# Two-layer token-mixing backbone with modulated norms, feed-forward blocks and four mixers

A Trainium2 kernel in Tile, and a series of changes to it. Each change is traced through the code, then its result is given.

The kernel keeps the activations in eight SBUF tiles `X[d]` and runs, per layer, a feed-forward block, a mixing stage with an output projection, and a second feed-forward block. `w_load`, `w_conv` and `w_next` stream the weights in the order of `wlist`: a DMA into `raw`, then a rounded `whi` on ScalarE and the remainder `wlo` on VectorE, and `mm3` adds three products per contraction block in PSUM. Normalised inputs are split the same way into `hh{d}` and `hl{d}` tiles of 512 columns, two halves of `S = 256`; in the last layer the second feed-forward block works on 256 columns only. In `gates`, `pg` collects the eight blocks in four 32-row groups, `gg` is its SBUF copy, and the `pz` matmul applies `wg` across the partitions. Dependencies between reads and writes order the engines, and a tile waits for a free slot of its tag before its first write.

## The inputs

The reference program's inputs, by name, type and shape:

~~~text
x: float32 [1, 256, 1024]
c: float32 [1, 1024]
ctx: float32 [1, 256, 1024]
c_ctx: float32 [1024]
w_mod: float32 [2, 1024, 9216]
b_mod: float32 [2, 9216]
ffn1_w1: float32 [2, 1024, 2816]
ffn1_w3: float32 [2, 1024, 2816]
ffn1_w2: float32 [2, 2816, 1024]
w_in: float32 [2, 1024, 2336]
na_q_norm: float32 [2, 64]
na_k_norm: float32 [2, 64]
na_rpb: float32 [2, 4, 15, 31]
gla_w_gate_f: float32 [2, 16, 128]
gla_b_gate_f: float32 [2, 128]
gla_w_gate_b: float32 [2, 16, 128]
gla_b_gate_b: float32 [2, 128]
gla_norm: float32 [2, 64]
gqa_q_norm: float32 [2, 64]
gqa_k_norm: float32 [2, 64]
w_out: float32 [2, 1024, 1024]
ffn2_w1: float32 [2, 1024, 2816]
ffn2_w3: float32 [2, 1024, 2816]
ffn2_w2: float32 [2, 2816, 1024]
~~~

## The kernel

This version passes the check below. Parts that the changes do not touch are left out, as marked.

~~~python
from contextlib import ExitStack, nullcontext
import concourse.bass as bass
import concourse.tile as tile
from concourse import mybir
from concourse._compat import with_exitstack
F32 = mybir.dt.float32
F32R = mybir.dt.float32r
U8 = mybir.dt.uint8
AF = mybir.ActivationFunctionType
ALU = mybir.AluOpType
AX = mybir.AxisListType
PSUM = bass.MemoryType.PSUM
P = 128
D = 1024
KD = 8
S = 256
T = 512
NF = 22
FA = 12
EPS = 1e-6
LEVELS = (64, 32, 16, 8, 4, 2, 1)
LEAD = 2
LAGS = {3: ((6, 6), (4, 4)), 6: ((6, 6), (4, 4)), 0: ((6, 6), (4, 4))}
SPLIT = 2
SPLITO = 2
SKIP = 4
PR = 50
POOLD = ((1, 3, 5, 7), (1, 3, 5, 7))
QB = 2
AHEAD = {3: (1, 1), 6: (0, 2), 0: (0, 2)}
HLD = (2, 6)
FK = (0, 2, 4, 6, 1, 3, 5, 7)
BANKS = {"M": 3, "A": 2, "B": 3}
TAGS = ("MBB", "MBB")
SHIFT = "pp"
PRT = ("sq", 2)
PTB = 2
WB = 4
BB = 10
ORDER = "GNQRFf"
RATES = ((1.5, 1, 0.75), (1.5, 1.4, 0.5))
C_ID, C_COS, C_SIN, C_GM, C_BO, C_NM = 0, 128, 192, 256, 512, 516
C_N = 772
F_L, F_S = 0, 512
F_N = 768
V_NAQ, V_NAK, V_BF, V_BB = 0, 1, 2, 3
R_GQ, R_GK, R_GN, R_N = 0, 256, 384, 640
def bc(ap, n):
    return bass.AP(tensor=ap.tensor, offset=ap.offset, ap=[list(x) for x in ap.ap] + [[0, n]])
def bhead(ap, n):
    a = [list(x) for x in ap.ap]
    return bass.AP(tensor=ap.tensor, offset=ap.offset, ap=a[:2] + [[0, n]] + a[2:])
def bmid(ap, n):
    a = [list(x) for x in ap.ap]
    return bass.AP(tensor=ap.tensor, offset=ap.offset, ap=a[:-1] + [[0, n]] + a[-1:])
@with_exitstack
def tile_backbone(ctx: ExitStack, tc: tile.TileContext, a: dict, out: bass.AP):
    nc = tc.nc
    cp = ctx.enter_context(tc.tile_pool(name="const", bufs=1))
    wp = ctx.enter_context(tc.tile_pool(name="weights", bufs=1))
    xp = ctx.enter_context(tc.tile_pool(name="stream", bufs=1))
    sp = ctx.enter_context(tc.tile_pool(name="small", bufs=8))
    mm = ctx.enter_context(tc.tile_pool(name="mm", bufs=1, space=PSUM))
    def bank(tag, name):
        return mm.tile([P, 512], F32, tag=tag, name=name, bufs=BANKS[tag])
    def mmt(name):
        return bank("M", name)
    def small(n, name):
        return sp.tile([P, n], F32, tag=name, name=name, bufs=2 if name[0] in "de" else 8)
    cin = cp.tile([P, KD, 32], F32, name="cin")
    nc.scalar.dma_start(out=cin, in_=a["cin"])
    cst = cp.tile([P, C_N], F32, name="cst")
    nc.scalar.dma_start(out=cst[:, 0:128], in_=a["cst"][:, 0:128])
    bmod = cp.tile([P, 2, 72], F32, name="bmod")
# ... lines 75 to 79 left out
    X = [xp.tile([P, T], F32, name=f"X{d}") for d in range(KD)]
    lvl = cp.tile([P, len(LEVELS) - 2, 32], U8, name="lvl")
    vec = cp.tile([P, 2, 4], F32, name="vec")
    def load_x(d):
        nc.sync.dma_start(out=X[d], in_=a["xin"][:, d])
    def load_rest(pool):
        nc.sync.dma_start(out=cst[:, 128:], in_=a["cst"][:, 128:])
        nc.sync.dma_start(out=vec, in_=a["vec"])
        nc.vector.tensor_scalar(out=vec[:, :, V_NAQ], in0=vec[:, :, V_NAQ], scalar1=-0.125, scalar2=None, op0=ALU.mult)
        t = pool.tile([P, T], F32, tag="sl", name="lvlf", bufs=2)
        n = (len(LEVELS) - 2) * 32
        nc.sync.dma_start(out=t[:, :n], in_=a["lvl"])
        nc.vector.tensor_copy(lvl.rearrange("p a b -> p (a b)"), t[:, :n])
    ident = cst[:, C_ID:C_ID + 128]
    ones = cp.tile([P, 128], F32, name="ones")
    nc.gpsimd.memset(ones, 1.0)
    mhalf = cp.tile([P, 8], F32, name="mhalf")
# ... lines 97 to 99 left out
    mods = [cp.tile([P, 72, 2], F32, name=f"mod{l}") for l in range(2)]
    def mods_load(q, pool, tiles):
        for k in range(KD):
            tag, n = ("wmod", 3) if q == 3 and k % 2 else (("gh", FA) if (q * KD + k) % 2 else ("gl", FA))
            if q < 3:
                raw = pool.tile([P, T], F32R, tag=tag, name="wfirst", bufs=FA).bitcast(F32)
            else:
                if k % 2 == 0:
                    raw2 = pool.tile([P, 2, 512], F32, tag="mprod" if k == 0 else "wmod", name="wfirst", bufs=2 if k == 0 else 3)
# ... lines 109 to 114 left out
    def mods_product(ps, k, tile_):
        for j in range(4):
            nc.tensor.matmul(ps[32 * j:32 * j + 32, :P], sc[:, k, :], tile_[:, j * P:(j + 1) * P],
                             start=(k == 0), stop=(k == KD - 1))
    def mods_first(q, tiles, pool, ps=None):
# ... lines 120 to 123 left out
        with tc.high_priority(offset=PR):
            sb = pool.tile([P, T], F32, tag="g", name="modsb", bufs=2)
# ... lines 126 to 131 left out
    def mod_module(l, m, pool, crow, behind):
        acc = pool.tile([P, 2, KD], F32, tag="macc", name="macc", bufs=2)
        for i in range(KD):
            raw = pool.tile([P, D], F32, tag="wmod", name="wmod", bufs=3)
            nc.sync.dma_start(out=raw, in_=a["wmodt"][l, m, i])
            for s in range(2):
                prod = pool.tile([P, D], F32, tag="mprod", name="mprod", bufs=2)
# ... lines 139 to 146 left out
        yield
    def mcol(l, m, d, s):
        return mods[l][:, 8 * m + d, s:s + 1]
    wlist = []
    def ffn_units(l, f):
        w1, w3, w2 = a[f"f{f}w1"], a[f"f{f}w3"], a[f"f{f}w2"]
        for f0, f1 in ((0, FA), (FA, NF)):
            for t in range(f0, f1):
                wlist.append((w1[l, t], KD, 128))
                wlist.append((w3[l, t], KD, 128))
            h = (f1 - f0) // 2
            for m in range(KD):
                for p in range(2):
                    wlist.append((w2[l, m, :, f0 + p * h:f0 + p * h + h, :], h, 128))
    for l in range(2):
        ffn_units(l, 1)
        for u in ORDER:
            if u == "G":
                for t in range(2):
                    wlist.append((a["wgv"][l, t], 4, 256))
                wlist.append((a["wgqk"][l, 0], KD, 128))
                wlist.append((a["wgate"][l], KD, 32))
                wlist.append((a["wgqk"][l, 1], KD, 128))
            elif u in "RNQF":
                name, n = {"F": ("wfou", 2), "R": ("wgr", 2), "N": ("wna", 6), "Q": ("wgqa", 4)}[u]
                for t in range(n):
                    wlist.append((a[name][l, t], 4, 256))
        for m in range(KD):
            wlist.append((a["wout"][l, m], KD, 128))
        ffn_units(l, 2)
    ready = []
    pos = [0]
    wlo = [None]
    loaded = []
    lead = [LEAD]
    ltail = [LEAD]
    def w_load():
        if pos[0] < len(wlist):
            src, k, n = wlist[pos[0]]
            pos[0] += 1
            raw = wp.tile([P, 1024], F32, tag="raw", name="raw", bufs=3)
            nc.sync.dma_start(out=raw[:, :k * n], in_=src)
            loaded.append((raw, k, n))
    def w_conv(pool=None, after=None):
        if not loaded:
            w_load()
        if not loaded:
            return
        raw, k, n = loaded.pop(0)
        tp, nb = (wp, 4) if pool is None else (pool, 1)
        hi = tp.tile([P, 1024], F32R, tag="whi", name="whi", bufs=nb)
        nc.scalar.copy(hi[:, :k * n], raw[:, :k * n])
        lo = tp.tile([P, 1024], F32R, tag="wlo", name="wlo", bufs=nb)
        with tc.issue_after(after) if after is not None else nullcontext():
            wlo[0] = nc.vector.tensor_tensor(out=lo[:, :k * n], in0=raw[:, :k * n], in1=hi[:, :k * n].bitcast(F32), op=ALU.subtract).ins
        ready.append((hi[:, :k * n].rearrange("p (k n) -> p k n", k=k),
                      lo[:, :k * n].rearrange("p (k n) -> p k n", k=k),
                      raw[:, :k * n].rearrange("p (k n) -> p k n", k=k)))
    def w_fill(after=None):
        while len(ready) < lead[0] + 1 and (loaded or pos[0] < len(wlist)):
            w_conv(after=after)
    def w_next():
        w_fill()
        while len(ready) + len(loaded) < LEAD + 1 and pos[0] < len(wlist):
            w_load()
        return ready.pop(0)
    def split_tiles(d):
        return (xp.tile([P, T], F32R, tag=f"hh{d}", name=f"hh{d}"),
                xp.tile([P, T], F32R, tag=f"hl{d}", name=f"hl{d}"))
    hooks = []
    gate = [None, False]
    def after_products(n, fn):
        if n:
            hooks.append([n, fn])
        else:
            fn()
    def product(parts, ps, first, last):
        for i, (w, x) in enumerate(parts):
            pinned = gate[0] is not None and (gate[1] or (first and i == 0))
            gate[1] = False
            with tc.issue_after(gate[0]) if pinned else nullcontext():
                nc.tensor.matmul(ps, w, x, start=first and i == 0, stop=last and i == len(parts) - 1)
        for e in list(hooks):
            e[0] -= 1
            if e[0] == 0:
                hooks.remove(e)
                e[1]()
    def mm3(ps, w, k, xh, xl, first, last):
        wh, wl = w[:2]
        product(((wh[:, k, :], xh), (wh[:, k, :], xl), (wl[:, k, :], xh)), ps, first, last)
    def norm_square(st, pool, d, s0, s1, eng=nc.gpsimd):
        c = slice(s0 * S, s1 * S)
        if d == 0:
            st["ss"] = pool.tile([P, T], F32, tag="ss", name="ss", bufs=1)
            nc.scalar.activation(st["ss"][:, c], X[d][:, c], AF.Square)
            return
        if d < KD - 1 or "last" not in st:
            sq = pool.tile([P, T], F32, tag="sq", name="sq", bufs=2)
            if d == KD - 1:
                st["last"] = sq
        else:
            sq = st["last"]
        nc.scalar.activation(sq[:, c], X[d][:, c], AF.Square)
        merge = d < KD - 1 or bool(st.get("merge"))
        if merge:
            (nc.vector if d == KD - 1 else eng).tensor_tensor(out=st["ss"][:, c], in0=st["ss"][:, c], in1=sq[:, c], op=ALU.add)
        if d == KD - 1:
            for s in range(s0, s1):
                after_products(st["lag"][s] if st.get("lag") else 0, lambda s=s: norm_stat(st, s))
    def norm_stat(st, s):
        with tc.high_priority(offset=PR):
            pb = bank("B", "pb")
            pin = tc.keep_in_program_order if st.get("lag") else None
            for t in range(2):
                c = slice(s * S + t * P, s * S + (t + 1) * P)
                o = pb[:, S + t:S + t + 1]
                i = nc.tensor.matmul(o, st["ss"][:, c], ones[:, 0:1], start=True, stop=bool(st.get("merge")))
                if not st.get("merge"):
                    nc.tensor.matmul(o, st["last"][:, c], ones[:, 0:1], start=False, stop=True)
                if pin is not None and t == 0:
                    pin(i)
            if pin:
                gate[:] = [i.ins, True]
            ms = small(2, "ms")
            nc.vector.tensor_scalar(out=ms, in0=pb[:, S:S + 2], scalar1=1.0 / D, scalar2=EPS, op0=ALU.mult, op1=ALU.add)
            rs = small(2, "rs")
            st["pow"] = nc.gpsimd.tensor_tensor(out=rs, in0=ms, in1=mhalf[:, :2], op=ALU.pow).ins
        st["pb", s] = pb
        after_products(st["lag2"][s] if st.get("lag") else 0, lambda: norm_bcast(st, s, pb, rs))
    def norm_bcast(st, s, pb, rs):
        with tc.high_priority(offset=PR):
            for t in range(2):
                i = nc.tensor.transpose(pb[:, t * P:(t + 1) * P], bc(rs[:, t], P), ident)
                if st.get("lag") and t == 0:
                    tc.keep_in_program_order(i)
            if st.get("lag"):
                gate[:] = [i.ins, True]
        if "apply" in st:
            st["apply"](s)
    def norm_apply(*args):
        with tc.high_priority(offset=PR):
            norm_apply_(*args)
    def norm_apply_(st, l, m, pool, s, d0=0, d1=KD):
        h = st.setdefault("h", {})
        c = slice(s * S, (s + 1) * S)
        for d in range(d0, d1):
            if d not in h:
                h[d] = split_tiles(d)
            hh, hl = h[d]
            tmp = pool.tile([P, S], F32, tag="htmp", name="htmp", bufs=4)
            nc.vector.scalar_tensor_tensor(out=tmp, in0=X[d][:, c], scalar=mcol(l, m + 1, d, s),
                                           in1=st["pb", s][:, :S], op0=ALU.mult, op1=ALU.mult)
            nc.scalar.activation(hh[:, c], tmp, AF.Identity, bias=mcol(l, m, d, s))
            if d in POOLD[s]:
                nc.scalar.activation(tmp, tmp, AF.Identity, bias=mcol(l, m, d, s))
                nc.gpsimd.tensor_tensor(out=hl[:, c], in0=tmp, in1=hh[:, c].bitcast(F32), op=ALU.subtract)
            else:
                st["hl", s, d] = nc.vector.scalar_tensor_tensor(out=hl[:, c], in0=tmp, scalar=mcol(l, m, d, s),
                                               in1=hh[:, c].bitcast(F32), op0=ALU.add, op1=ALU.subtract).ins
    def norm_state(l, m, n):
        lag = LAGS[m] if n > S else (None, None)
        st = {"lag": lag[0], "lag2": lag[1], "merge": n > S, "h": {}}
        ltail[0] = AHEAD[m][1] if n > S else LEAD
        def apply(s):
            norm_apply(st, l, m, npool, s)
            if s == n // S - 1:
                lead[0] = LEAD
            if s == 0:
                for i in range(AHEAD[m][0] if n > S else 0):
                    w_conv(after=st["hl", 0, HLD[0]])
            elif AHEAD[m][0]:
                w_fill(after=st["hl", 1, HLD[1]])
        st["apply"] = apply
        return st
    def down_order(ns, split):
        tail = split if ns > 1 else 0
        return ([(mt, 0, ns) for mt in range(KD - tail)] +
                [(mt, s, s + 1) for s in range(ns) for mt in range(KD - tail, KD) if tail])
    def step(bg):
        with tc.high_priority(offset=0):
            next(bg, None)
    def ffn(l, m, st, n, pool, npool, bg, after, start=None):
        ns = n // S
        h = st.setdefault("h", {})
        for f0, f1 in ((0, FA), (FA, NF)):
            G = {}
            def finish(p1, p3):
                sl = pool.tile([P, T], F32, tag="sl", name="sl", bufs=2)
                nc.scalar.activation(sl[:, :n], p1[:, :n], AF.Silu)
                g = pool.tile([P, T], F32, tag="g", name="g", bufs=2)
                nc.vector.tensor_tensor(out=g[:, :n], in0=p3[:, :n], in1=sl[:, :n], op=ALU.mult)
                gh = pool.tile([P, T], F32R, tag="gh", name="gh", bufs=FA)
                nc.scalar.copy(gh[:, :n], g[:, :n])
                gl = pool.tile([P, T], F32R, tag="gl", name="gl", bufs=FA)
                nc.vector.tensor_tensor(out=gl[:, :n], in0=g[:, :n], in1=gh[:, :n].bitcast(F32), op=ALU.subtract)
                G[len(G)] = (gh, gl)
                if f0 or len(G) > (SKIP if start else 0):
                    step(bg)
                    step(bg)
            fs = list(range(f0, f1))
            if f0 == 0:
                ps, ws = {}, {}
                for f in (0, 1):
                    for j in range(2):
                        ps[f, j] = bank("M" if f == 0 else "A", "p13")
                steps = [(s, 0, KD) for s in range(ns)]
                if start is not None:
                    steps = [(s, k0, k0 + 2) for k0 in range(0, KD, 2) for s in range(ns)]
                for i, (s, k0, k1) in enumerate(steps):
                    if start is not None:
                        start(s, k0, k1)
                    c = slice(s * S, (s + 1) * S)
                    for f in (0, 1):
                        for j in range(2):
                            if (f, j) not in ws:
                                ws[f, j] = w_next()
                        for k in range(k0, k1):
                            for j in range(2):
                                mm3(ps[f, j][:, c], ws[f, j], k, h[k][0][:, c], h[k][1][:, c],
                                    i == 0 and k == k0, i == len(steps) - 1 and k == k1 - 1)
                        if i == len(steps) - 1:
                            finish(ps[f, 0], ps[f, 1])
                fs = fs[2:]
            for f in fs:
                w1 = w_next()
                w3 = w_next()
                p1, p3 = bank("M", "p1"), bank("M", "p3")
                for ps, w in ((p1, w1), (p3, w3)):
                    for k in range(KD):
                        mm3(ps[:, :n], w, k, h[k][0][:, :n], h[k][1][:, :n], k == 0, k == KD - 1)
                finish(p1, p3)
            nk = f1 - f0
            held = {}
            for mt, s0, s1 in down_order(ns, SPLIT if f1 == NF else 0):
                if mt not in held:
                    if mt == KD - 1 and f1 == NF:
                        lead[0] = ltail[0]
                    held[mt] = [w_next(), w_next()]
                ws = held[mt]
                c = slice(s0 * S, s1 * S)
                py = bank("M", "py")
                for kk in range(nk):
                    mm3(py[:, c], ws[kk // (nk // 2)], kk % (nk // 2), G[kk][0][:, c], G[kk][1][:, c], kk == 0, kk == nk - 1)
                evac(l, m + 2, mt, py, s0, s1)
                if f1 == NF:
                    after(mt, s0, s1)
                if s1 == ns:
                    step(bg)
                    step(bg)
        for _ in bg:
            pass
    def evac(*args):
        with tc.high_priority(offset=PR):
            evac_(*args)
    def evac_(l, m, mt, py, s0, s1):
        for s in range(s0, s1):
            c = slice(s * S, (s + 1) * S)
            nc.vector.scalar_tensor_tensor(out=X[mt][:, c], in0=py[:, c], scalar=mcol(l, m, mt, s),
                                           in1=X[mt][:, c], op0=ALU.mult, op1=ALU.add)
    def mixing(l, st, pool, npool):
        last = l == 1
        ntx = 2 if last else 4
        nx = ntx * P
        pairs_all = (0, 1)
        pairs_q = (0,) if last else (0, 1)
        row = pool.tile([P, R_N], F32, name="row", bufs=1)
        nc.sync.dma_start(out=row, in_=a["row"][l])
        wg = pool.tile([P, 2, 128], F32, name="wg", bufs=1)
        nc.sync.dma_start(out=wg, in_=a["wg"][:, l])
        def big(name, tag="b", bufs=BB, n=T):
            return pool.tile([P, n], F32, tag=tag, name=name, bufs=bufs)
        h = st["h"]
        mix = [pool.tile([P, 2, 256], F32, name=f"mix{p}", bufs=1) for p in pairs_q]
        def tok_unit(pairs, res):
            ws = [w_next(), w_next()]
            for p in pairs:
                res[p] = mmt("pt").rearrange("p (t n) -> p t n", t=2)
                for half in range(2):
                    wh, wl = ws[half][:2]
                    for kp in ((0, 2), (1, 3)):
                        for t in range(2):
                            c = slice((2 * p + t) * P, (2 * p + t + 1) * P)
                            for k in kp:
                                kk = 4 * half + k
                                o = res[p][:, t, :]
                                hh, hl = h[kk][0][:, c], h[kk][1][:, c]
                                product(((hh, wh[:, k, :]), (hh, wl[:, k, :]), (hl, wh[:, k, :])), o,
                                        half == 0 and t == 0 and k == 0, half == 1 and t == 1 and k == 3)
                yield p
        def feat_unit(n, cuts):
            w = w_next()
            ps = mmt("pf")
            for c0, c1 in zip(cuts, cuts[1:] + (n,)):
                for k in FK:
                    mm3(ps[:, c0:c1], w, k, h[k][0][:, c0:c1], h[k][1][:, c0:c1], c0 == 0 and k == FK[0], c1 == n and k == FK[-1])
                yield ps
        def rms_tok(ps, nh, copy=True, scale=1.0 / 64):
            n = 2 * nh
            sq = big("sqt", tag="w", bufs=WB)
            sqv = sq[:, :n * 64].rearrange("p (t h d) -> p t h d", t=2, h=nh)
            if copy:
                o = big("nt", tag="w", bufs=WB)
                ov = o[:, :n * 64].rearrange("p (t h d) -> p t h d", t=2, h=nh)
                nc.scalar.copy(ov, ps)
                ps = ov
            nc.scalar.activation(sqv, ps, AF.Square)
            ms = small(8, "ms8")
            nc.vector.tensor_reduce(out=ms[:, :n], in_=sq[:, :n * 64].rearrange("p (n d) -> p n d", d=64), axis=AX.X, op=ALU.add)
            nc.vector.tensor_scalar(out=ms[:, :n], in0=ms[:, :n], scalar1=scale, scalar2=EPS, op0=ALU.mult, op1=ALU.add)
            rs = small(8, "rs8")
            nc.gpsimd.tensor_tensor(out=rs[:, :n], in0=ms[:, :n], in1=mhalf[:, :n], op=ALU.pow)
            if not copy:
                o = big("nt", tag="w", bufs=WB)
                ov = o[:, :n * 64].rearrange("p (t h d) -> p t h d", t=2, h=nh)
            nc.vector.tensor_tensor(out=ov, in0=ps, in1=bc(rs[:, :n].rearrange("p (t h) -> p t h", t=2), 64), op=ALU.mult)
            return o
        g = {}
        def gates():
            wh, wl, wf = w_next()
            pg = mmt("pg")
            for k in range(KD):
                j = 32 * (k % 4)
                nc.tensor.matmul(pg[j:j + 32, :], wf[:, k, :], h[k][0].bitcast(F32), start=k < 4, stop=4 < k)
            for k in range(KD):
                nc.tensor.matmul(pg[0:32, :], wh[:, k, :], h[k][1], start=False, stop=k == KD - 1)
            gg = big("gg")
            nc.scalar.copy(gg, pg)
            yield
            g["B"] = [big("Bf"), big("Bb")]
            t1, t2 = [], []
            for dr in range(2):
                pz = bank("A", "pz")
                nc.tensor.matmul(pz, wg[:, dr, :], gg, start=True, stop=True)
                b_ap = vec[:, l, V_BF + dr:V_BF + dr + 1]
                t1.append(big("t1"))
                nc.scalar.activation(t1[dr], pz, AF.Abs, bias=b_ap)
                t2.append(big("t2"))
                nc.vector.tensor_scalar(out=t2[dr], in0=pz, scalar1=b_ap, scalar2=0.0, op0=ALU.add, op1=ALU.min)
            yield
            last_act = None
            for fn, kw in ((AF.Exp, dict(scale=-1.0)), (AF.Ln, dict(bias=1.0))):
                for dr in range(2):
                    with tc.issue_after(last_act) if last_act is not None else nullcontext():
                        last_act = nc.scalar.activation(t1[dr], t1[dr], fn, **kw).ins
            for dr in range(2):
                B = g["B"][dr]
                nc.vector.tensor_tensor(out=t2[dr], in0=t2[dr], in1=t1[dr], op=ALU.subtract)
                for c in range(4):
                    o_, i_ = B[:, c * P:(c + 1) * P], t2[dr][:, c * P:(c + 1) * P]
                    if dr:
                        o_, i_ = o_[:, ::-1], i_[:, ::-1]
                    nc.vector.tensor_tensor_scan(out=o_, data0=ones, data1=i_, initial=0.0, op0=ALU.mult, op1=ALU.add)
        def gla():
            Bf, Bb = g["B"]
            qg, kg, vg = g["q"], g["k"], g["v"]
            lastc = lambda B, dr: B.rearrange("p (c t) -> p c t", c=4)[:, :, 0 if dr else 127]
            S_of = []
            for dr, B in ((0, Bf), (1, Bb)):
                e16 = small(4, "e16")
                nc.vector.tensor_scalar(out=e16, in0=lastc(B, dr), scalar1=1.0 / 16, scalar2=None, op0=ALU.mult)
                eL = small(4, f"eL{dr}")
                nc.scalar.activation(eL, e16, AF.Exp)
                ku = big("ku")
                order = (2, 3, 0, 1) if dr == 0 else (3, 2, 1, 0)
                for c in order[:3]:
                    cc = slice(c * P, (c + 1) * P)
                    nc.scalar.activation(ku[:, cc], B[:, cc], AF.Exp, scale=-1.0 / 16, bias=e16[:, c:c + 1])
                    nc.gpsimd.tensor_tensor(out=ku[:, cc], in0=ku[:, cc], in1=kg[:, cc], op=ALU.mult)
                pt = bank("A", "kut")
                for c in order[:3]:
                    cc = slice(c * P, (c + 1) * P)
                    nc.tensor.transpose(pt[:, cc], ku[:, cc], ident)
                kut = big("kut")
                lo_, hi_ = (0, 3 * P) if 3 not in order[:3] else (0, T)
                for c in order[:3]:
                    cc = slice(c * P, (c + 1) * P)
# ... lines 523 to 525 left out
                for c in order[:3]:
                    pu = bank("A", "pu")
                    nc.tensor.matmul(pu[:, :256], kut[:, c * P:(c + 1) * P], vg[c // 2][:, c % 2, :], start=True, stop=True)
                    Sn = pool.tile([P, 256], F32, tag="st", name="st", bufs=7)
# ... lines 530 to 543 left out
            AT = big("AT", tag="AT", bufs=1, n=4 * nx).rearrange("p (h x) -> p h x", h=4)
            ATd = big("ATd")[:, :4 * ntx * 32].rearrange("p (h x) -> p h x", h=4)
            nc.gpsimd.memset(ATd, 0.0)
            def place(dst, src, w, sib):
                dst = dst.rearrange("p (c i) -> p c i", i=P)
                src = src.rearrange("p (c i) -> p c i", i=w)
                for b in range(P // w):
                    rows = slice(w * b, w * b + w)
                    o = dst[rows, :, w * (b ^ sib):w * (b ^ sib) + w]
                    if b % 2:
                        nc.scalar.copy(o, src[rows])
                    else:
                        nc.vector.tensor_copy(o, src[rows])
# ... lines 557 to 631 left out
        def rev(ap):
            return ap.rearrange("p (b c) -> p b c", c=64)[:, :, ::-1]
        def split_k(src, hp, p, dst, gain, st=256):
            pt = bank("B", "ptr")
            for t in range(2):
                nc.tensor.transpose(pt[:, t * P:(t + 1) * P], src[:, t * st + hp * 128:t * st + hp * 128 + 128], ident)
            for r in range(2):
# ... lines 639 to 644 left out
                else:
                    nc.scalar.activation(d[a_, c], pt[a_, :256], AF.Copy, scale=gain[a_])
                    nc.vector.scalar_tensor_tensor(out=d[b_, c], in0=pt[a_, :256], scalar=gain[a_], in1=d[a_, c].bitcast(F32),
                                                   op0=ALU.mult, op1=ALU.subtract)
        def to_feat(src, hp, p, dst, gain, flip=False):
            pt = bank("B", "ptr")
            for t in range(2):
                nc.tensor.transpose(pt[:, t * P:(t + 1) * P], src[:, t * 256 + hp * 128:t * 256 + hp * 128 + 128], ident)
            o = dst[:, p * 256:(p + 1) * 256]
            if flip:
                nc.scalar.activation(o.rearrange("p (b c) -> p b c", c=64), rev(pt[:, :256]), AF.Copy, scale=gain)
            else:
                nc.scalar.activation(o, pt[:, :256], AF.Copy, scale=gain)
        def attend(tg, t, qs, ks, vs, po, c0, bias):
# ... lines 659 to 661 left out
            for e in range(2):
# ... lines 663 to 666 left out
                p_ = npool.tile([P, T], F32, tag=PRT[0], name="pr", bufs=PRT[1])
# ... lines 668 to 678 left out
            rx = pool.tile([P, P], F32, tag="rx", name="rx", bufs=2)
# ... lines 680 to 682 left out
            for half in range(nkt // 2):
# ... lines 684 to 688 left out
                prT = pool.tile([P, T], F32, tag="prT", name="prTs", bufs=PTB)
# ... lines 690 to 700 left out
        def split_q(src, p):
            hi = pool.tile([P, 2, 256], F32R, tag="qhi", name="qhi", bufs=QB)
            lo = pool.tile([P, 2, 256], F32R, tag="qlo", name="qlo", bufs=QB)
# ... lines 704 to 717 left out
        def attend_pair(tg, p, src, ks, vs, bias_of, out):
# ... lines 719 to 731 left out
            rb = npool.tile([P, S], F32, tag="htmp", name="rb", bufs=4)
# ... lines 733 to 738 left out
        def deliver(*args):
            if not h_free:
                pending.append(args)
            else:
                split_out(*args)
        def split_out(k, src, p, eng):
            c = slice(p * 256, p * 256 + 256)
            if k not in fm:
                fm[k] = split_tiles(k)
            hh, hl = fm[k]
            nc.scalar.copy(hh[:, c], src[:, c])
            eng.tensor_tensor(out=hl[:, c], in0=src[:, c], in1=hh[:, c].bitcast(F32), op=ALU.subtract)
        nqT = [big(f"nqT{i}", tag=f"T{i}", bufs=1) for i in range(2)]
        nkS = [pool.tile([P, T], F32R, name=f"nkS{i}", bufs=1) for i in range(4)]
        nv = {}
        slots = 4 if last else 3
        biases = pool.tile([P, 2 * slots + 1, 256], F32, name="biases", bufs=1)
        def bias_load(heads):
            rp = a["na_rpb"]
            for hd in heads:
                for r in range(4):
                    o = rp.offset + ((l * 4 + hd) * 15 + 7 - r) * 31 - 48
                    nc.sync.dma_start(
                        out=biases[(r % 2) * 64:(r % 2) * 64 + 64, 2 * (hd % slots) + r // 2].rearrange("p (a b) -> p a b", a=4),
                        in_=bass.AP(tensor=rp.tensor, offset=o, ap=[[1, 64], [31, 4], [1, 64]]))
        def bias_mask(heads):
            for hd in heads:
                b = biases[:, 2 * (hd % slots):2 * (hd % slots) + 2]
                nc.gpsimd.tensor_tensor(out=b, in0=bmid(cst[:, C_NM:C_NM + 256], 2), in1=b, op=ALU.subtract)
        def bias_in():
            bias_load(range(slots))
            yield
        def bias_ready():
            nc.gpsimd.memset(biases[:, 2 * slots], 0.0)
            bias_mask(range(slots))
            yield
        def head_bias(hd, t):
            i = 2 * (hd % slots) + t
            return biases[:, i:2 * slots + 1:2 * slots - i]
        def na_qk(dst, pairs, gcol):
            ru = {}
            for p in tok_unit(pairs, ru):
                nn = rms_tok(ru[p].rearrange("p t (h d) -> p t h d", h=4), 4)
                for hp in range(2):
                    if gcol == V_NAQ:
                        to_feat(nn, hp, p, dst[hp], vec[:, l, gcol:gcol + 1], p == 0)
                    else:
                        split_k(nn, hp, p, dst, vec[:, l, gcol:gcol + 1])
                yield
        def na_v():
            ru = {}
            for p in tok_unit(pairs_all, ru):
                v = big(f"nv{p}", tag=f"nv{p}", bufs=1).rearrange("p (t h d) -> p t h d", t=2, h=4)
                nc.scalar.copy(v, ru[p].rearrange("p t (h d) -> p t h d", h=4))
                nv[p] = v
                yield
        def na_attend():
            for hp in range(2):
                vs = [[nv[i // 2][:, i % 2, 2 * hp + e, :] for i in range(4)] for e in range(2)]
                for p in pairs_q:
                    yield from attend_pair(TAGS[0], p, [(nqT[hp], 0), (nqT[hp], 1)], nkS[2 * hp:2 * hp + 2], vs,
                                           lambda e, t: head_bias(2 * hp + e, t), nqT[hp])
                    deliver(2 + hp, nqT[hp], p, nc.gpsimd)
                    if hp == 0 and p == 0 and slots < 4:
                        bias_load((3,))
                        bias_mask((3,))
# ... lines 805 to 825 left out
        gkS = [pool.tile([P, T], F32R, name=f"gkS{i}", bufs=1) for i in range(2)]
        gv = {}
        def gqa_q():
            ru = {}
            for p in tok_unit(pairs_q, ru):
                o = gq_norm(ru[p].rearrange("p t (h d) -> p t h d", h=4), 4, R_GQ, p == 0)
                for i in range(2):
                    to_feat(o, i, p, gqT[i], -0.125)
                yield
        def gqa_kv():
            ru = {}
            for p in tok_unit(pairs_all, ru):
                o = gq_norm(ru[p][:, :, 0:128].rearrange("p t (h d) -> p t h d", h=2), 2, R_GK, p == 0)
                split_k(o, 0, p, gkS, None, 128)
                v = pool.tile([P, 2, 2, 64], F32, tag=f"gv{p}", name="gv", bufs=1)
                nc.scalar.copy(v, ru[p][:, :, 128:256].rearrange("p t (h d) -> p t h d", h=2))
                gv[p] = v
                yield
        def gqa_attend():
            for kv in range(2):
                o = gqT[kv]
                vs = [gv[i // 2][:, i % 2, kv, :] for i in range(4)]
                for p in pairs_q:
                    yield from attend_pair(TAGS[1], p, [(gqT[kv], 0), (gqT[kv], 1)], [gkS[kv]] * 2, [vs] * 2, None, o)
                    deliver(6 + kv, o, p, nc.vector)
        def fourier_in(U):
            U["c"] = [big("fou") for _ in range(2)]
            nc.sync.dma_start(out=U["c"][0], in_=a["fou"][:, F_L:F_L + 512])
            nc.sync.dma_start(out=U["c"][1][:, :256], in_=a["fou"][:, F_S:F_S + 256])
            ru = {}
            for p in tok_unit(pairs_q, ru):
                U[p] = big("U")
                nc.scalar.copy(U[p].rearrange("p (t n) -> p t n", t=2), ru[p])
                yield
        def fourier(U, fm):
            fl, fs = U["c"]
            ys = [big("fy") for _ in range(2)]
            for p in pairs_q:
# ... lines 864 to 871 left out
                for mt in range(2):
# ... lines 873 to 876 left out
                    q = npool.tile([P, S], F32, tag="htmp", name="fq", bufs=4)
# ... lines 878 to 884 left out
        def collect(k):
            pt = bank("A", "pmx")
            for t in range(ntx):
                nc.tensor.transpose(pt[:, t * P:(t + 1) * P], mix[t // 2][:, t % 2, k * P:(k + 1) * P], ident)
            hh, hl = fm[4 + k] = split_tiles(4 + k)
            nc.scalar.copy(hh[:, :nx], pt[:, :nx])
            nc.vector.tensor_tensor(out=hl[:, :nx], in0=pt[:, :nx], in1=hh[:, :nx].bitcast(F32), op=ALU.subtract)
        active = []
        def background():
            for e in list(active):
                e[2] += e[1]
                while e in active and e[2] >= 1:
                    e[2] -= 1
                    try:
                        next(e[0])
                    except StopIteration:
                        active.remove(e)
        def gla_r():
            rr = {}
            for p in tok_unit(pairs_q, rr):
                gr = mix[p]
                nc.scalar.activation(gr, rr[p], AF.Silu)
                nc.gpsimd.tensor_tensor(out=gr, in0=gr, in1=bmid(row[:, R_GN:R_GN + 256], 2), op=ALU.mult)
                yield
# ... lines 909 to 939 left out
        U = {}
# ... lines 941 to 962 left out
        return fm
    def out_proj(l, mx, n, after):
        ns = n // S
        held = {}
        for mt, s0, s1 in down_order(ns, SPLITO):
            if mt not in held:
                if mt == KD - 1:
                    lead[0] = ltail[0]
                held[mt] = w_next()
            c = slice(s0 * S, s1 * S)
            py = bank("M", "pyo")
            for k in range(KD):
                mm3(py[:, c], held[mt], k, mx[k][0][:, c], mx[k][1][:, c], k == 0, k == KD - 1)
            evac(l, 5, mt, py, s0, s1)
            after(mt, s0, s1)
    def mod_modules(ms, pool):
        crow = pool.tile([P, 2, D], F32, name="crow", bufs=1)
        v = a["crow"]
        nc.sync.dma_start(out=crow, in_=bass.AP(tensor=v.tensor, offset=v.offset, ap=[[0, P], [D, 2], [1, D]]))
        nc.scalar.activation(crow, crow, AF.Silu)
        for l, m in ms:
            yield from mod_module(l, m, pool, crow, lambda: wlo[0])
    npool = ctx.enter_context(tc.tile_pool(name="norm", bufs=1))
    st = {"merge": False}
    for l in range(2):
        last = l == 1
        n2 = S if last else T
        with tc.tile_pool(name=f"ffn1_{l}", bufs=1) as fp:
            st1 = norm_state(l, 3, T)
            after = lambda mt, s0, s1: norm_square(st1, npool, mt, s0, s1)
            if l == 0:
                first = [[] for _ in range(4)]
                ld = mods_load(0, fp, first[0])
                ps0 = bank("B", "modps")
                for d in range(KD):
                    if d % 2 == 0:
# ... lines 999 to 1001 left out
                        mods_product(ps0, d // 2, first[0][-1])
                    norm_square(st, npool, d, 0, 2, nc.vector)
                for _ in ld:
                    mods_product(ps0, len(first[0]) - 1, first[0][-1])
# ... lines 1006 to 1013 left out
                def start(s, k0, k1):
                    norm_apply(st, 0, 0, npool, s, k0, k1)
                    if s == 1 and k1 < KD:
                        mods_first(k1 // 2, first[k1 // 2], fp)
                ffn(l, 0, st, T, fp, npool, mod_modules([(0, m) for m in range(2, 8)], fp), after, start)
            else:
                ffn(l, 0, st, T, fp, npool, mod_modules([(1, m) for m in range(3, 9)], fp), after)
        with tc.tile_pool(name=f"mix_{l}", bufs=1) as ap_:
            mx = mixing(l, st1, ap_, npool)
            st2 = norm_state(l, 6, n2)
            out_proj(l, mx, n2, lambda mt, s0, s1: norm_square(st2, npool, mt, s0, s1, nc.gpsimd))
        with tc.tile_pool(name=f"ffn2_{l}", bufs=1) as fp:
            st = norm_state(1, 0, T)
            if last:
                fin = lambda mt, s0, s1: nc.scalar.dma_start(out=out[:, mt], in_=X[mt][:, :S])
                ffn(l, 6, st2, n2, fp, npool, iter(()), fin)
            else:
                fin = lambda mt, s0, s1: norm_square(st, npool, mt, s0, s1)
                ffn(l, 6, st2, n2, fp, npool, mod_modules([(0, 8)] + [(1, m) for m in range(3)], fp), fin)
def _constants():
    import numpy as np
# ... lines 1035 to 1039 left out
    for g in range(2):
        b = slice(g * 64, g * 64 + 64)
        fou[b, F_S + g * 64:F_S + g * 64 + 64] = np.cos(ang) / 128
        fou[b, F_S + 128 + g * 64:F_S + 128 + g * 64 + 64] = np.sin(ang) / 128
    i = np.arange(256)
    ang = 2 * np.pi * (i[:, None] * i[None, :] % 256) / 256
    for t in range(2):
        b = slice(t * 128, t * 128 + 128)
        fou[:, F_L + 256 * t:F_L + 256 * t + 129] = np.cos(ang)[b, 0:129]
        fou[:, F_L + 256 * t + 129:F_L + 256 * t + 256] = np.sin(ang)[b, 1:128]
# ... lines 1050 to 1070 left out
def _arrays(inp):
# ... lines 1072 to 1085 left out
    def feat(w, c0, n, m):
        w = w[:, :, c0:c0 + n]
        return w.reshape(2, KD, P, n // m, m).transpose(0, 3, 2, 1, 4).reshape(2, n // m, P, KD * m)
    def tok(w, c0):
        w = w[:, :, c0:c0 + 256]
        return w.reshape(2, 2, 4, P, 256).transpose(0, 1, 3, 2, 4).reshape(2, 2, P, 1024)
# ... lines 1092 to 1107 left out
    for l in range(2):
        vec[:, l, V_NAQ] = np.tile(g["na_q_norm"][l], 2)
        vec[:, l, V_NAK] = np.tile(g["na_k_norm"][l], 2)
        vec[:, l, V_BF] = g["gla_b_gate_f"][l]
        vec[:, l, V_BB] = g["gla_b_gate_b"][l]
        row[l, :, R_GQ:R_GQ + 256] = np.tile(g["gqa_q_norm"][l], 4)
        row[l, :, R_GK:R_GK + 128] = np.tile(g["gqa_k_norm"][l], 2)
        row[l, :, R_GN:R_GN + 256] = np.tile(g["gla_norm"][l], 4)
# ... lines 1116 to 1122 left out
def kernel(**inputs):
# ... lines 1124 to 1129 left out
    for name, v in arrs.items():
        feed[f"in_{name}_dram"] = v
        aps[name] = nc.dram_tensor(f"in_{name}_dram", v.shape, mybir.dt.from_np(v.dtype), kind="ExternalInput").ap()
    out = nc.dram_tensor("out_0_dram", (P, KD, S), F32, kind="ExternalOutput").ap()
# ... lines 1134 to 1139 left out
~~~

## The check

Each version is built for the chip and then run in the instruction-level simulator with its race detector on. The run must end, and the outputs must be finite and agree with the reference within bounds. A version can fail by a data race (a PSUM bank conflict among them), a semaphore race, a deadlock, NaN or inf, wrong values, a read of memory that it has not written, or a refusal by the build. The simulator fills memory that was never written with NaN and refuses most reads of bytes that still belong to an earlier tile. Tile gives a tile its slot at its first write; tiles of one tag take their slots in the order in which the code first writes them, while other ready work may be reordered; a deadlock over slots is found when the kernel is built.

## Change 1, to the kernel above

~~~diff
--- before.py
+++ after.py
@@ -195,13 +195,24 @@
         raw, k, n = loaded.pop(0)
         tp, nb = (wp, 4) if pool is None else (pool, 1)
         hi = tp.tile([P, 1024], F32R, tag="whi", name="whi", bufs=nb)
+        if n == 32:
+            both = hi.rearrange("p (k two h n) -> p k two h n", k=k, two=2, h=2)
+            src = raw[:, :k * n].rearrange("p (k n) -> p k n", k=k)
+            with nullcontext() if after is not None else nullcontext():
+                for i in range(2):
+                    nc.scalar.copy(both[:, :, i, 0, :], src)
+            with tc.issue_after(after) if after is not None else nullcontext():
+                for i in range(2):
+                    wlo[0] = nc.vector.tensor_tensor(out=both[:, :, i, 1, :], in0=src, in1=both[:, :, i, 0, :].bitcast(F32),
+                                                     op=ALU.subtract).ins
+            ready.append((hi.rearrange("p (k n) -> p k n", k=k),))
+            return
         nc.scalar.copy(hi[:, :k * n], raw[:, :k * n])
         lo = tp.tile([P, 1024], F32R, tag="wlo", name="wlo", bufs=nb)
         with tc.issue_after(after) if after is not None else nullcontext():
             wlo[0] = nc.vector.tensor_tensor(out=lo[:, :k * n], in0=raw[:, :k * n], in1=hi[:, :k * n].bitcast(F32), op=ALU.subtract).ins
         ready.append((hi[:, :k * n].rearrange("p (k n) -> p k n", k=k),
-                      lo[:, :k * n].rearrange("p (k n) -> p k n", k=k),
-                      raw[:, :k * n].rearrange("p (k n) -> p k n", k=k)))
+                      lo[:, :k * n].rearrange("p (k n) -> p k n", k=k)))
     def w_fill(after=None):
         while len(ready) < lead[0] + 1 and (loaded or pos[0] < len(wlist)):
             w_conv(after=after)
@@ -232,7 +243,7 @@
                 hooks.remove(e)
                 e[1]()
     def mm3(ps, w, k, xh, xl, first, last):
-        wh, wl = w[:2]
+        wh, wl = w
         product(((wh[:, k, :], xh), (wh[:, k, :], xl), (wl[:, k, :], xh)), ps, first, last)
     def norm_square(st, pool, d, s0, s1, eng=nc.gpsimd):
         c = slice(s0 * S, s1 * S)
@@ -422,7 +433,7 @@
             for p in pairs:
                 res[p] = mmt("pt").rearrange("p (t n) -> p t n", t=2)
                 for half in range(2):
-                    wh, wl = ws[half][:2]
+                    wh, wl = ws[half]
                     for kp in ((0, 2), (1, 3)):
                         for t in range(2):
                             c = slice((2 * p + t) * P, (2 * p + t + 1) * P)
@@ -462,15 +473,12 @@
             return o
         g = {}
         def gates():
-            wh, wl, wf = w_next()
+            (w,) = w_next()
             pg = mmt("pg")
             for k in range(KD):
-                j = 32 * (k % 4)
-                nc.tensor.matmul(pg[j:j + 32, :], wf[:, k, :], h[k][0].bitcast(F32), start=k < 4, stop=4 < k)
-            for k in range(KD):
-                nc.tensor.matmul(pg[0:32, :], wh[:, k, :], h[k][1], start=False, stop=k == KD - 1)
+                product(((w[:, k, :], h[k][0]), (w[:, k, :], h[k][1])), pg, k == 0, k == KD - 1)
             gg = big("gg")
-            nc.scalar.copy(gg, pg)
+            nc.scalar.copy(gg[0:64], pg[0:64])
             yield
             g["B"] = [big("Bf"), big("Bb")]
             t1, t2 = [], []
~~~

The gate weight becomes one `whi` tile of alternating high and low column groups, `gates` multiplies it through `product`, and only `gg[0:64]` is copied from `pg`. Two things are to be checked: whether every partition of `gg` that the `pz` matmul reads has been written, and whether each of the four 32-column groups in `both` is filled before `w[:, k, :]` is used.

`gg = big("gg")` is a tile of 128 partitions from the mixing pool. It is written by `nc.scalar.copy(gg[0:64], pg[0:64])`, so 64 partitions receive data. Its readers are the two matmuls `nc.tensor.matmul(pz, wg[:, dr, :], gg, start=True, stop=True)`, one per `dr`. The Trainium skill's TensorE page gives a matmul as `lhsT.T @ rhs`, so each contracts all 128 partitions of `gg`. Rows 64 to 127 are read without a write. The pool `mix_0` opens after `ffn1_0` has closed, so those bytes still belong to earlier tiles.

In `both`, 8 blocks of 2 x 2 x 32 columns make up all 1024 columns of `hi`. The two copies fill `h = 0`, the two subtractions fill `h = 1`, each for `i` 0 and 1. All four 32-column groups are complete before `w[:, k, :]` is multiplied, so this place holds.

The break comes at the first `pz` matmul, `dr == 0`, where the read of `gg` is refused. A chip would be harmed too: stale rows times `wg[64:128]` would be summed into `pz`.

Verdict: it reads memory that it has not written, or goes out of bounds.

Result: the version read memory that it had not written, or went out of bounds.

~~~text
RuntimeError: Attempt to read data for sbuf tensor gg_3569 (id: 646) accessed memory that's potentially conflicting with
  - whi_247 (line 197, id: 62)
  - g_2798 (line 347, id: 513)
~~~

## Change 2, to the kernel above

This one passes the check and is taken as given; a later change starts from it.

~~~diff
--- before.py
+++ after.py
@@ -318,6 +318,19 @@
                 w_fill(after=st["hl", 1, HLD[1]])
         st["apply"] = apply
         return st
+    def scaled_shift(st, l, m):
+        for d in range(KD):
+            hh, hl = st["h"][d]
+            for c in (T, T + 1):
+                nc.scalar.copy(hh[:, c:c + 1], mcol(l, m, d, 0))
+                nc.vector.tensor_tensor(out=hl[:, c:c + 1], in0=mcol(l, m, d, 0), in1=hh[:, c:c + 1].bitcast(F32), op=ALU.subtract)
+    def scaled_split(st, l, m, d):
+        hh, hl = st["h"][d]
+        x, c = X[d][:, :S], slice(S, T)
+        with tc.high_priority(offset=PR):
+            nc.scalar.activation(hh[:, c], x, AF.Copy, scale=mcol(l, m + 1, d, 0))
+            nc.vector.scalar_tensor_tensor(out=hl[:, c], in0=x, scalar=mcol(l, m + 1, d, 0), in1=hh[:, c].bitcast(F32),
+                                           op0=ALU.mult, op1=ALU.subtract)
     def down_order(ns, split):
         tail = split if ns > 1 else 0
         return ([(mt, 0, ns) for mt in range(KD - tail)] +
~~~

## Change 3, on top of change 2

~~~diff
--- before.py
+++ after.py
@@ -211,8 +211,8 @@
             w_load()
         return ready.pop(0)
     def split_tiles(d):
-        return (xp.tile([P, T], F32R, tag=f"hh{d}", name=f"hh{d}"),
-                xp.tile([P, T], F32R, tag=f"hl{d}", name=f"hl{d}"))
+        return (xp.tile([P, T + 2], F32R, tag=f"hh{d}", name=f"hh{d}"),
+                xp.tile([P, T + 2], F32R, tag=f"hl{d}", name=f"hl{d}"))
     hooks = []
     gate = [None, False]
     def after_products(n, fn):
@@ -343,11 +343,21 @@
         h = st.setdefault("h", {})
         for f0, f1 in ((0, FA), (FA, NF)):
             G = {}
-            def finish(p1, p3):
+            def finish(p1, p3, scaled=False):
                 sl = pool.tile([P, T], F32, tag="sl", name="sl", bufs=2)
-                nc.scalar.activation(sl[:, :n], p1[:, :n], AF.Silu)
                 g = pool.tile([P, T], F32, tag="g", name="g", bufs=2)
-                nc.vector.tensor_tensor(out=g[:, :n], in0=p3[:, :n], in1=sl[:, :n], op=ALU.mult)
+                if scaled:
+                    rb = pool.tile([P, S], F32, name="rb", bufs=1)
+                    nc.scalar.copy(rb, st["pb", 0][:, :S])
+                    b = small(2, "dsh")
+                    for j, p in enumerate((p1, p3)):
+                        nc.vector.tensor_copy(b[:, j:j + 1], p[:, S:S + 1])
+                        nc.vector.tensor_tensor(out=(sl, g)[j][:, :n], in0=p[:, :n], in1=rb, op=ALU.mult)
+                    nc.scalar.activation(sl[:, :n], sl[:, :n], AF.Silu, bias=b[:, 0:1])
+                    nc.vector.scalar_tensor_tensor(out=g[:, :n], in0=g[:, :n], scalar=b[:, 1:2], in1=sl[:, :n], op0=ALU.add, op1=ALU.mult)
+                else:
+                    nc.scalar.activation(sl[:, :n], p1[:, :n], AF.Silu)
+                    nc.vector.tensor_tensor(out=g[:, :n], in0=p3[:, :n], in1=sl[:, :n], op=ALU.mult)
                 gh = pool.tile([P, T], F32R, tag="gh", name="gh", bufs=FA)
                 nc.scalar.copy(gh[:, :n], g[:, :n])
                 gl = pool.tile([P, T], F32R, tag="gl", name="gl", bufs=FA)
@@ -368,17 +378,19 @@
                 for i, (s, k0, k1) in enumerate(steps):
                     if start is not None:
                         start(s, k0, k1)
-                    c = slice(s * S, (s + 1) * S)
                     for f in (0, 1):
+                        scaled = f == 0 and ns == 1
+                        c = slice(S, T + 2) if scaled else slice(s * S, (s + 1) * S)
+                        o = slice(0, T + 2 - S) if scaled else c
                         for j in range(2):
                             if (f, j) not in ws:
                                 ws[f, j] = w_next()
                         for k in range(k0, k1):
                             for j in range(2):
-                                mm3(ps[f, j][:, c], ws[f, j], k, h[k][0][:, c], h[k][1][:, c],
+                                mm3(ps[f, j][:, o], ws[f, j], k, h[k][0][:, c], h[k][1][:, c],
                                     i == 0 and k == k0, i == len(steps) - 1 and k == k1 - 1)
                         if i == len(steps) - 1:
-                            finish(ps[f, 0], ps[f, 1])
+                            finish(ps[f, 0], ps[f, 1], scaled)
                 fs = fs[2:]
             for f in fs:
                 w1 = w_next()
@@ -479,9 +491,9 @@
             pg = mmt("pg")
             for k in range(KD):
                 j = 32 * (k % 4)
-                nc.tensor.matmul(pg[j:j + 32, :], wf[:, k, :], h[k][0].bitcast(F32), start=k < 4, stop=4 < k)
+                nc.tensor.matmul(pg[j:j + 32, :], wf[:, k, :], h[k][0][:, :T].bitcast(F32), start=k < 4, stop=4 < k)
             for k in range(KD):
-                nc.tensor.matmul(pg[0:32, :], wh[:, k, :], h[k][1], start=False, stop=k == KD - 1)
+                nc.tensor.matmul(pg[0:32, :], wh[:, k, :], h[k][1][:, :T], start=False, stop=k == KD - 1)
             gg = big("gg")
             nc.scalar.copy(gg, pg)
             yield
~~~

The `split_tiles` tiles gain two columns, `gates` slices to `:T`, and with `ns == 1` the first pair in `ffn` multiplies columns `S:T + 2` and finishes through the `scaled` branch. Two things are to be checked: whether columns `S:T + 2` of each `h[k]` hold scaled input and shift before `mm3` reads them, and whether `st["pb", 0]` is complete when `rb` is copied.

In the last layer `n2 = S`, so `ns` is 1 in `ffn(l, 6, st2, n2, fp, npool, iter(()), fin)`. `norm_state` gives `st2` an empty `h`, and `out_proj` gets a callback that runs `norm_square` alone. Its last call leads to `norm_apply_`, which makes the tiles with `h[d] = split_tiles(d)` and writes `hh[:, c]` and `hl[:, c]` with `c = slice(s * S, (s + 1) * S)`, columns 0 to 255.

For `f == 0` the product reads `c = slice(S, T + 2)`, columns 256 to 513. The written and the read ranges share no column. Tag `hh0` has one buffer, so the bytes of columns 256 to 511 still belong to an earlier tile of that tag.

`lag` is `None` for `n == S`, so `norm_stat` and `norm_bcast` run at once, and both transposes fill `pb[:, 0:256]` before `finish` copies `rb`. That place holds.

The first product, `k = 0` and `j = 0`, comes before `finish` and reads `h[0][0][:, c]`. The read of `hh0` is refused there; a chip would multiply stale columns.

Verdict: it reads memory that it has not written, or goes out of bounds.

Result: the version read memory that it had not written, or went out of bounds.

~~~text
RuntimeError: Attempt to read data for sbuf tensor hh0_14531 (id: 2312) accessed memory that's potentially conflicting with
  - hh0_12163 (line 214, id: 1980)
~~~

## Change 4, to the kernel above

~~~diff
--- before.py
+++ after.py
@@ -476,7 +476,7 @@
             t1, t2 = [], []
             for dr in range(2):
                 pz = bank("A", "pz")
-                nc.tensor.matmul(pz, wg[:, dr, :], gg, start=True, stop=True)
+                nc.tensor.matmul(pz, wg[0:64, dr, :], gg[0:64], start=True, stop=True)
                 b_ap = vec[:, l, V_BF + dr:V_BF + dr + 1]
                 t1.append(big("t1"))
                 nc.scalar.activation(t1[dr], pz, AF.Abs, bias=b_ap)
~~~

In `gates`, the `pz` matmul now contracts only partitions `0:64` of `wg` and `gg` instead of all 128. Two things are to be checked: whether rows `0:64` of `gg` carry the contributions of all `KD` blocks accumulated in `pg`, and whether rows `0:64` of `wg` hold every weight those rows of `gg` need.

The first loop of `gates` writes block `k` to `pg[j:j + 32, :]` with `j = 32 * (k % 4)`. Rows 0 to 31 get blocks 0 and 4, rows 32 to 63 blocks 1 and 5, rows 64 to 95 blocks 2 and 6, rows 96 to 127 blocks 3 and 7. The second loop adds the small `h[k][1]` terms of all eight blocks to rows 0 to 31. `nc.scalar.copy(gg, pg)` carries all 128 rows over. The four row groups meet only in the `pz` matmul, which contracts partitions. With `gg[0:64]` the high parts of blocks 2, 3, 6 and 7 never enter: 4 x 128 = 512 of the 1024 input features lose their main term.

`wg` is loaded whole, 128 rows, and both operands start at partition 0. Rows 0 to 63 of `wg` are the weights for rows 0 to 63 of `gg`, so this place holds.

Every byte read was written and stays finite. `pz` feeds `t1` and `t2`, then the decay sums `B` that `gla` exponentiates, so the gates and the output have wrong values.

Verdict: it gives wrong values.

Result: the version gave wrong values.

~~~text
output 0 (1, 256, 1024): relative error 1.923e-01 (under 2e-2 is asked for); farthest at (0, 165, 360): -1.5541735887527466 for 1.2650004625320435
~~~
